# Shorter hand-off from normalisation to the transposed, modulated hi/lo operands: half-width release of the second row block and direct rounding out of PSUM

A Trainium2 kernel in raw Bass, reviewed for correctness before it was run.

## The reference

~~~python
import jax, jax.numpy as jnp
from jax import lax
import numpy as np
D_MODEL = 1024
BATCH = 1
SEQ = 256
DEPTH = 2
N_MIXERS = 3
Q_BLOCK = 128
ROPE_THETA = 500000.0
EPS = 1e-6
MAX_POS_OFFSET = 4096
SB_HEADS = 8
SB_HEAD_DIM = D_MODEL // SB_HEADS
MLA_HEADS = 8
MLA_Q_LORA = 256
MLA_KV_LORA = 128
MLA_NOPE_DIM = 128
MLA_ROPE_DIM = 64
MLA_V_DIM = D_MODEL // MLA_HEADS
DSA_HEADS = 8
DSA_KV_HEADS = 2
DSA_HEAD_DIM = 128
DSA_ROT_DIM = DSA_HEAD_DIM // 4
IDX_HEADS = 8
IDX_DIM = 64
IDX_ROT_DIM = IDX_DIM // 4
DSA_TOPK_MAX = 256
DSA_IN_WIDTH = (DSA_HEADS * DSA_HEAD_DIM + 2 * DSA_KV_HEADS * DSA_HEAD_DIM
                + IDX_HEADS * IDX_DIM + IDX_DIM + IDX_HEADS)
D_FF = 2816
N_EXPERTS = 8
TOP_K = 2
D_FF_EXPERT = 1408
kernel_name = 'hybrid_sb_mla_dsa_moe_adaln'
def _n_layers_of(period, phase):
    return len(range(phase, DEPTH, period))
def _rmsnorm(x, g):
    xf = x.astype(jnp.float32)
    y = xf * lax.rsqrt(jnp.mean(xf * xf, axis=-1, keepdims=True) + EPS)
    return (y * g.astype(jnp.float32)).astype(x.dtype)
def _rope_tables(positions, rot_dim):
    inv_freq = ROPE_THETA ** (-jnp.arange(0, rot_dim, 2, dtype=jnp.float32) / rot_dim)
    ang = positions.astype(jnp.float32)[..., None] * inv_freq
    return jnp.cos(ang), jnp.sin(ang)
def _apply_rope(x, cos, sin):
    rot = 2 * cos.shape[-1]
    if x.ndim == 4:
        cos, sin = cos[:, :, None, :], sin[:, :, None, :]
    xr = x[..., :rot].astype(jnp.float32)
    x1, x2 = xr[..., :rot // 2], xr[..., rot // 2:]
    xr = jnp.concatenate([x1 * cos - x2 * sin, x2 * cos + x1 * sin], axis=-1).astype(x.dtype)
    return jnp.concatenate([xr, x[..., rot:]], axis=-1)
def _swiglu(h, w_gu, w_down):
    a, b = jnp.split(h @ w_gu, 2, axis=-1)
    return (jax.nn.silu(a) * b) @ w_down
def _stick_breaking(h, w_in, w_out):
    B, S, _ = h.shape
    q, k, v = jnp.split((h @ w_in).reshape(B, S, 3 * SB_HEADS, SB_HEAD_DIM), 3, axis=2)
    scale = SB_HEAD_DIM ** -0.5
    outs = []
    for start in range(0, S, Q_BLOCK):
        end = start + Q_BLOCK
        z = jnp.einsum('bqhd,bkhd->bhqk', q[:, start:end], k[:, :end]).astype(jnp.float32) * scale
        mask = jnp.arange(end)[None, :] < jnp.arange(start, end)[:, None]
        log_beta = jax.nn.log_sigmoid(z)
        log_fail = jnp.where(mask, jax.nn.log_sigmoid(-z), 0.0)
        tail = lax.cumsum(log_fail, axis=3, reverse=True) - log_fail
        a = jnp.where(mask, jnp.exp(log_beta + tail), 0.0)
        outs.append(jnp.einsum('bhqk,bkhd->bqhd', a.astype(v.dtype), v[:, :end]))
    o = jnp.concatenate(outs, axis=1).reshape(B, S, SB_HEADS * SB_HEAD_DIM)
    return o @ w_out
def _causal_softmax_attention(q, k, v, scale):
    S = q.shape[1]
    outs = []
    for start in range(0, S, Q_BLOCK):
        end = start + Q_BLOCK
        s = jnp.einsum('bqhd,bkhd->bhqk', q[:, start:end], k[:, :end]).astype(jnp.float32) * scale
        mask = jnp.arange(end)[None, :] <= jnp.arange(start, end)[:, None]
        p = jax.nn.softmax(jnp.where(mask, s, -jnp.inf), axis=-1)
        outs.append(jnp.einsum('bhqk,bkhd->bqhd', p.astype(v.dtype), v[:, :end]))
    return jnp.concatenate(outs, axis=1)
def _mla(h, cos, sin, w_in, g_q, w_q_up, g_kv, w_kv_up, w_out):
    B, S, _ = h.shape
    c_q, c_kv, k_rope = jnp.split(h @ w_in, [MLA_Q_LORA, MLA_Q_LORA + MLA_KV_LORA], axis=-1)
    q = (_rmsnorm(c_q, g_q) @ w_q_up).reshape(B, S, MLA_HEADS, MLA_NOPE_DIM + MLA_ROPE_DIM)
    q_nope, q_rope = jnp.split(q, [MLA_NOPE_DIM], axis=-1)
    kv = (_rmsnorm(c_kv, g_kv) @ w_kv_up).reshape(B, S, MLA_HEADS, MLA_NOPE_DIM + MLA_V_DIM)
    k_nope, v = jnp.split(kv, [MLA_NOPE_DIM], axis=-1)
    q_rope = _apply_rope(q_rope, cos, sin)
    k_rope = _apply_rope(k_rope, cos, sin)
    q = jnp.concatenate([q_nope, q_rope], axis=-1)
    k = jnp.concatenate([k_nope, jnp.broadcast_to(k_rope[:, :, None, :], (B, S, MLA_HEADS, MLA_ROPE_DIM))], axis=-1)
    o = _causal_softmax_attention(q, k, v, (MLA_NOPE_DIM + MLA_ROPE_DIM) ** -0.5)
    return o.reshape(B, S, MLA_HEADS * MLA_V_DIM) @ w_out
def _dsa(h, cos_a, sin_a, cos_i, sin_i, w_in, g_kidx, w_out):
    B, S, _ = h.shape
    widths = [DSA_HEADS * DSA_HEAD_DIM, DSA_KV_HEADS * DSA_HEAD_DIM, DSA_KV_HEADS * DSA_HEAD_DIM,
              IDX_HEADS * IDX_DIM, IDX_DIM]
    cuts = [int(i) for i in np.cumsum(widths)]
    q, k, v, q_idx, k_idx, w_idx = jnp.split(h @ w_in, cuts, axis=-1)
    q = _apply_rope(q.reshape(B, S, DSA_HEADS, DSA_HEAD_DIM), cos_a, sin_a)
    k = _apply_rope(k.reshape(B, S, DSA_KV_HEADS, DSA_HEAD_DIM), cos_a, sin_a)
    v = v.reshape(B, S, DSA_KV_HEADS, DSA_HEAD_DIM)
    q_idx = _apply_rope(q_idx.reshape(B, S, IDX_HEADS, IDX_DIM), cos_i, sin_i)
    k_idx = _apply_rope(_rmsnorm(k_idx, g_kidx), cos_i, sin_i)
    w_idx = w_idx.astype(jnp.float32) * (IDX_HEADS ** -0.5)
    n_sel = min(DSA_TOPK_MAX, S // 4)
    group = DSA_HEADS // DSA_KV_HEADS
    gather = jax.vmap(lambda t, i: t[i])
    outs = []
    for start in range(0, S, Q_BLOCK):
        end = start + Q_BLOCK
        n_keys = min(S, max(end, n_sel))
        q_pos = jnp.arange(start, end)
        logits = jnp.einsum('bqhd,bkd->bqhk', q_idx[:, start:end], k_idx[:, :n_keys]).astype(jnp.float32) * IDX_DIM ** -0.5
        score = jnp.einsum('bqhk,bqh->bqk', jax.nn.relu(logits), w_idx[:, start:end])
        score = jnp.where(jnp.arange(n_keys)[None, None, :] <= q_pos[None, :, None], score, -jnp.inf)
        _, sel = lax.top_k(score, n_sel)
        valid = sel <= q_pos[None, :, None]
        k_sel = gather(k, sel)
        v_sel = gather(v, sel)
        qg = q[:, start:end].reshape(B, Q_BLOCK, DSA_KV_HEADS, group, DSA_HEAD_DIM)
        s = jnp.einsum('bqgnd,bqkgd->bqgnk', qg, k_sel).astype(jnp.float32) * DSA_HEAD_DIM ** -0.5
        p = jax.nn.softmax(jnp.where(valid[:, :, None, None, :], s, -jnp.inf), axis=-1)
        o = jnp.einsum('bqgnk,bqkgd->bqgnd', p.astype(v.dtype), v_sel)
        outs.append(o.reshape(B, Q_BLOCK, DSA_HEADS * DSA_HEAD_DIM))
    return jnp.concatenate(outs, axis=1) @ w_out
def _moe(h, w_router, b_router, w_gu, w_down):
    logits = (h @ w_router).astype(jnp.float32) + b_router.astype(jnp.float32)
    top_vals, top_idx = lax.top_k(logits, TOP_K)
    top_w = jax.nn.softmax(top_vals, axis=-1)
    gates = jnp.sum(jax.nn.one_hot(top_idx, N_EXPERTS, dtype=jnp.float32) * top_w[..., None], axis=-2)
    out = jnp.zeros_like(h)
    for e in range(N_EXPERTS):
        out = out + gates[..., e:e + 1].astype(h.dtype) * _swiglu(h, w_gu[e], w_down[e])
    return out
def setup_inputs(seed: int = 0) -> dict:
    key = jax.random.key(seed)
    keys = iter(jax.random.split(key, 40))
    def nrm(shape, scale):
        return jax.random.normal(next(keys), shape, jnp.float32) * scale
    def gain(shape):
        return 1.0 + nrm(shape, 0.02)
    d = D_MODEL
    n_a, n_b, n_c = _n_layers_of(N_MIXERS, 0), _n_layers_of(N_MIXERS, 1), _n_layers_of(N_MIXERS, 2)
    n_dense, n_moe = _n_layers_of(2, 0), _n_layers_of(2, 1)
    x = nrm((BATCH, SEQ, d), 1.0)
    c = nrm((BATCH, d), 1.0)
    offset = jax.random.randint(next(keys), (BATCH, 1), 0, MAX_POS_OFFSET, dtype=jnp.int32)
    positions = offset + jnp.arange(SEQ, dtype=jnp.int32)[None, :]
    return {
        'x': x,
        'c': c,
        'positions': positions,
        'ada_w': nrm((DEPTH, d, 6 * d), 0.5 * d ** -0.5),
        'ada_b': nrm((DEPTH, 6 * d), 0.02),
        'norm_g': gain((DEPTH, 4, d)),
        'sb_w_in': nrm((n_a, d, 3 * SB_HEADS * SB_HEAD_DIM), d ** -0.5),
        'sb_w_out': nrm((n_a, SB_HEADS * SB_HEAD_DIM, d), (SB_HEADS * SB_HEAD_DIM) ** -0.5),
        'mla_w_in': nrm((n_b, d, MLA_Q_LORA + MLA_KV_LORA + MLA_ROPE_DIM), d ** -0.5),
        'mla_g_q': gain((n_b, MLA_Q_LORA)),
        'mla_w_q_up': nrm((n_b, MLA_Q_LORA, MLA_HEADS * (MLA_NOPE_DIM + MLA_ROPE_DIM)), MLA_Q_LORA ** -0.5),
        'mla_g_kv': gain((n_b, MLA_KV_LORA)),
        'mla_w_kv_up': nrm((n_b, MLA_KV_LORA, MLA_HEADS * (MLA_NOPE_DIM + MLA_V_DIM)), MLA_KV_LORA ** -0.5),
        'mla_w_out': nrm((n_b, MLA_HEADS * MLA_V_DIM, d), (MLA_HEADS * MLA_V_DIM) ** -0.5),
        'dsa_w_in': nrm((n_c, d, DSA_IN_WIDTH), d ** -0.5),
        'dsa_g_kidx': gain((n_c, IDX_DIM)),
        'dsa_w_out': nrm((n_c, DSA_HEADS * DSA_HEAD_DIM, d), (DSA_HEADS * DSA_HEAD_DIM) ** -0.5),
        'ffn_w_gu': nrm((n_dense, d, 2 * D_FF), d ** -0.5),
        'ffn_w_down': nrm((n_dense, D_FF, d), D_FF ** -0.5),
        'moe_w_router': nrm((n_moe, d, N_EXPERTS), d ** -0.5),
        'moe_b_router': nrm((n_moe, N_EXPERTS), 0.01),
        'moe_w_gu': nrm((n_moe, N_EXPERTS, d, 2 * D_FF_EXPERT), d ** -0.5),
        'moe_w_down': nrm((n_moe, N_EXPERTS, D_FF_EXPERT, d), D_FF_EXPERT ** -0.5),
    }
def reference(x, c, positions, ada_w, ada_b, norm_g, sb_w_in, sb_w_out, mla_w_in, mla_g_q,
              mla_w_q_up, mla_g_kv, mla_w_kv_up, mla_w_out, dsa_w_in, dsa_g_kidx, dsa_w_out,
              ffn_w_gu, ffn_w_down, moe_w_router, moe_b_router, moe_w_gu, moe_w_down):
    cond = jax.nn.silu(c)
    cos_m, sin_m = _rope_tables(positions, MLA_ROPE_DIM)
    cos_a, sin_a = _rope_tables(positions, DSA_ROT_DIM)
    cos_i, sin_i = _rope_tables(positions, IDX_ROT_DIM)
    counters = [0, 0, 0]
    for layer in range(DEPTH):
        mod = (cond @ ada_w[layer] + ada_b[layer])[:, None, :]
        sh_m, sc_m, g_m, sh_f, sc_f, g_f = jnp.split(mod, 6, axis=-1)
        gn = norm_g[layer]
        h = _rmsnorm(x, gn[0]) * (1.0 + sc_m) + sh_m
        kind = layer % N_MIXERS
        j = counters[kind]
        counters[kind] += 1
        if kind == 0:
            y = _stick_breaking(h, sb_w_in[j], sb_w_out[j])
        elif kind == 1:
            y = _mla(h, cos_m, sin_m, mla_w_in[j], mla_g_q[j], mla_w_q_up[j], mla_g_kv[j],
                     mla_w_kv_up[j], mla_w_out[j])
        else:
            y = _dsa(h, cos_a, sin_a, cos_i, sin_i, dsa_w_in[j], dsa_g_kidx[j], dsa_w_out[j])
        x = x + g_m * _rmsnorm(y, gn[1])
        h = _rmsnorm(x, gn[2]) * (1.0 + sc_f) + sh_f
        f = layer // 2
        if layer % 2 == 0:
            y = _swiglu(h, ffn_w_gu[f], ffn_w_down[f])
        else:
            y = _moe(h, moe_w_router[f], moe_b_router[f], moe_w_gu[f], moe_w_down[f])
        x = x + g_f * _rmsnorm(y, gn[3])
    return x
_drawn_inputs = setup_inputs
def setup_inputs(seed=0):
    import zlib
    import numpy as np
    out = dict(_drawn_inputs(seed))
    spreads = {}
    factors = {'mla_g_q': 5.632, 'mla_g_kv': 3.383, 'moe_b_router': 3.139}
    for name, (base, spread) in spreads.items():
        noise = np.random.default_rng([zlib.crc32(name.encode()), seed]).standard_normal(out[name].shape)
        drawn = base * np.exp(spread * noise) if base else spread * noise
        out[name] = __import__('jax').numpy.asarray(drawn.astype(out[name].dtype))
    for name, factor in factors.items():
        out[name] = (out[name] * factor).astype(out[name].dtype)
    return out
~~~

## The kernel before

This version passed the check below.

Parts that the change does not touch are left out, as marked.

~~~python
from contextlib import ExitStack
import concourse.bass as bass
from concourse import mybir
F32 = mybir.dt.float32
F32R = mybir.dt.float32r
I32 = mybir.dt.int32
ALU = mybir.AluOpType
ACT = mybir.ActivationFunctionType
AX = mybir.AxisListType
P = 128
T = 256
TC = T // P
D = 1024
DC = D // P
EPS = 1e-6
SB_H = 8
FF = 2816
FG = FF // 256
FC = FF // P
MLA_H = 8
QL, KVL, NOPE, ROPE = 256, 128, 128, 64
HR = ROPE // 2
MLA_IN = QL + KVL + ROPE
QW = NOPE + ROPE
KVW = 2 * P
E = 8
EF = 1408
EFC = EF // P
EW = (4, 4, 3)
EG = len(EW)
ED = (EFC + 1) // 2
VISITS = 2 * E
LW = 96
CAP = P
R = 6
PIECE = 2048
FAR = 2.0 ** 100
MAGIC = 12582912.0
TWO_PI = 6.283185307179586
PI_A, PI_B = 6.28125, 0.0019350051879882812
PI_C = TWO_PI - PI_A - PI_B
PI_MAX = 3.1415925
QKV_ORDER = ((0, 0), (1, 0), (2, 0), (0, 1), (1, 1), (2, 1), (3, 0), (3, 1), (4, 0), (4, 1), (5, 0), (5, 1))
QK_DONE = tuple(QKV_ORDER.index((g, 1)) + 1 for g in range(4))
COND_ROW = 20
NROWS = 21
def trunk(nc, x_d, c_d, pos_d, ada_w, ada_b, norm_g, sb_w_in, sb_w_out, mla_w_in, mla_g_q, mla_w_q_up,
# ... lines 48 to 99 left out
    NG = 4 * EG
    NK = NG + ED
# ... lines 102 to 119 left out
    with ctx:
# ... lines 121 to 253 left out
        NB = 3
        m_hi = w_hi + [sb("m_hi2", [P, PIECE], F32R, at=acc_at + 8192)]
        m_lo = w_lo + [sb("m_lo2", [P, PIECE], F32R, at=acc_at + 16384)]
        x_rows = nc.dram_tensor("x_rows", [(VISITS + 1) * P, D], F32, kind="Internal").ap()
        y_rows = nc.dram_tensor("y_rows", [(VISITS + 1) * P, D], F32, kind="Internal").ap()
        assert base + 45056 <= nc.sbuf_usable_end, (base, nc.sbuf_usable_end)
        ps = ctx.enter_context(nc.psum_tensor("ps", [P, 8, 512], F32))
        def sem(name):
            return ctx.enter_context(nc.semaphore(name))
        landed = [sem(f"landed{r}") for r in range(R)]
        s_x, s_rows, s_small, s_out = sem("s_x"), sem("s_rows"), sem("s_small"), sem("s_out")
        freed = sem("freed")
        hi_done = sem("hi_done")
        used = sem("used")
        consts, idn, turn_ok = sem("consts"), sem("idn"), sem("turn_ok")
        s_lat = sem("s_lat")
        c0_done = sem("c0_done")
        freqT, freq_ok = sem("freqT"), sem("freq_ok")
        rowsT = sem("rowsT")
        cols_ok = sem("cols_ok")
        gated_0 = sem("gated_0")
        y6_ok, out_half = sem("y6_ok"), sem("out_half")
        sqa_done, base_ok, gated_ok = sem("sqa_done"), sem("base_ok"), sem("gated_ok")
        cond_ok, ada_half, x47_ok, acc_ok = sem("cond_ok"), sem("ada_half"), sem("x47_ok"), sem("acc_ok")
        mod_mm, mod_ok = sem("mod_mm"), sem("mod_ok")
        gate_mm, gate_ok, bias_in = sem("gate_mm"), sem("gate_ok"), sem("bias_in")
        s_gain = [sem(f"s_gain{w}") for w in range(2)]
        ss_done, root_done, eps_ok = sem("ss_done"), sem("root_done"), sem("eps_ok")
        rstd_done = sem("rstd_done")
        x_done = sem("x_done")
        xhat_done = sem("xhat_done")
        tr_done = sem("tr_done")
        t_done, t_act, hThi, hTlo = sem("t_done"), sem("t_act"), sem("hThi"), sem("hTlo")
        kr_read, qr_read, e_x01, macc_a = sem("kr_read"), sem("qr_read"), sem("e_x01"), sem("macc_a")
        ev_qkv, v_c0 = sem("ev_qkv"), sem("v_c0")
        z_mm, ln_ok, sp_ok, sphi, splo = sem("z_mm"), sem("ln_ok"), sem("sp_ok"), sem("sphi"), sem("splo")
        tail_mm, a_ok, pv_mm, ev_v, unseen_ok = (sem("tail_mm"), sem("a_ok"), sem("pv_mm"), sem("ev_v"),
                                                 sem("unseen_ok"))
        oT_hi, oT_lo = sem("oT_hi"), sem("oT_lo")
        sil_ok, hid_ok = sem("sil_ok"), sem("hid_ok")
        gThi, gTlo = sem("gThi"), sem("gTlo")
        trig_a, trig_ok = sem("trig_a"), sem("trig_ok")
        trig_mm, trigT_ok = sem("trig_mm"), sem("trigT_ok")
        lat_q, cT_ok, cThi, cTlo, sq_ok = sem("lat_q"), sem("cT_ok"), sem("cThi"), sem("cTlo"), sem("sq_ok")
        kt_ok, swr_ok = sem("kt_ok"), sem("swr_ok")
        sum_mm, root_kv_ok, qs_ok = sem("sum_mm"), sem("root_kv_ok"), sem("qs_ok")
        kra_ok, kr_mm, kr_ok = sem("kra_ok"), sem("kr_mm"), sem("kr_ok")
        qr_up, qra_ok, qr_mm, qr_ok = sem("qr_up"), sem("qra_ok"), sem("qr_mm"), sem("qr_ok")
        q_up_mm, qT_ok, k_up_mm, kT_a, kT_d = sem("q_up_mm"), sem("qT_ok"), sem("k_up_mm"), sem("kT_a"), sem("kT_d")
        v_mm, v_a, v_d, pad_ok = sem("v_mm"), sem("v_a"), sem("v_d"), sem("pad_ok")
        s_mm, smax_ok, exp_ok, prob_ok, pT_mm, pT_d, pT_a = (sem("s_mm"), sem("smax_ok"), sem("exp_ok"), sem("prob_ok"),
                                                             sem("pT_mm"), sem("pT_d"), sem("pT_a"))
        xr_mm, xr_a, xr_d, bias_mm, bias_ok, mod_r = (sem("xr_mm"), sem("xr_a"), sem("xr_d"), sem("bias_mm"),
                                                      sem("bias_ok"), sem("mod_r"))
        lg_mm, wt_a, wt_ok, member_ok, pos_mm, visit_ok = (sem("lg_mm"), sem("wt_a"), sem("wt_ok"),
                                                           sem("member_ok"), sem("pos_mm"), sem("visit_ok"))
        row_ok, s_rows_x, s_xe, comb_ok = sem("row_ok"), sem("s_rows_x"), sem("s_xe"), sem("comb_ok")
        s_blank = sem("s_blank")
# ... lines 312 to 325 left out
        per_visit = [total[r] - before_visits[r] for r in range(R)]
        mod_no = {part: n + 1 for n, part in enumerate(((0, 0), (0, 1), (0, 2), (0, 3), (1, 0), (1, 1), (3, 0), (2, 0), (2, 1), (3, 1)))}
        t_before = (0, 4, 7)
        h_before = (0, 8, 14)
        def wait_piece(eng, n):
# ... lines 331 to 339 left out
        def paired_piece(n, third, q):
            if third == 2:
                seg = 4 + q // 4
                return ring[n % R][:, :].rearrange("p (k n) -> p k n", k=2), acc[:, seg * D:(seg + 1) * D]
            half = slice(512 * (q // 4), 512 * (q // 4) + 512)
            return (ring[n % R][:, :].rearrange("p (k s n) -> p k s n", k=2, s=2),
                    acc[:, 0:2 * D].rearrange("p (s n) -> p s n", s=2)[:, :, half])
        def chain(eng, step_sem):
            count = [0]
# ... lines 349 to 387 left out
        def _(pool):
# ... lines 389 to 421 left out
            for n in (1, 2, 3):
                gate_bias(n)
            pool.wait_ge(mod_ok, mod_no[2, 1])
            pool.wait_ge(hTlo, 20)
            for n in range(2):
                half = slice(ROPE * (1 - n), ROPE * (2 - n))
                pool.memset(krT[half, n, :], 0.0).then_inc(pad_ok, 1)
                pool.wait_ge(pad_ok, n + 1)
            pool.iota(slot_no[:, :], pattern=[[1, P]], base=0, channel_multiplier=0,
                      allow_small_or_imprecise_dtypes=True).then_inc(consts, 1)
            pool.wait_ge(s_blank, 32)
            pool.wait_ge(xhat_done, TC * 4)
            pool.wait_ge(row_ok, 1)
            for r in range(2):
                for c in range(TC):
                    n = TC * r + c
                    pool.indirect_dma_start(x_rows, bass.IndirectOffsetOnAxis(ap=row_in[:, n:n + 1], axis=0),
                                            xhat[:, c, :], None).then_inc(s_rows_x, 16)
            pool.wait_ge(s_rows_x, 16 * 2 * TC)
            pool.wait_ge(visit_ok, 1)
# ... lines 442 to 459 left out
            pool.wait_ge(comb_ok, 1)
            pool.tensor_tensor(xhat[:, 0, :], macc[:, 0, :], gate[1][:, :], ALU.mult).then_inc(gated_0, 1)
        @block.scalar
        def _(act):
# ... lines 464 to 484 left out
            def root(u, c, width=D):
                act.wait_ge(ss_done, TC * u + c + 1)
                act.activation(rstd[:, u, c:c + 1], ssq[:, u, c:c + 1], ACT.Sqrt, scale=1.0 / width,
                               bias=eps[:, 0:1]).then_inc(root_done, 1)
            def branch_squares(u, q, b0, m, out=junk, halves=range(TC)):
                for c in range(TC):
                    if c == 0:
                        act.wait_ge(c0_done, (q + 1) // 2)
                    else:
                        act.wait_ge(used, m + 1)
                    squares(q, c, ps[:, b0 + 2 * c:b0 + 2 * c + 2, :], out)
                    root(q, c)
                for c in halves:
                    act.wait_ge(x_done, TC * x_norm[u] + c + 1)
                    squares(u, c, x[:, c, :], out)
                    root(u, c)
            def early_squares(i, q, b0, m, out):
                act.wait_ge(used, m)
                act.wait_ge(ss_done, TC * q)
                for c in range(TC):
                    if 2 * i + c:
                        act.wait_ge(sqa_done, 2 * i + c)
                    act.activation(out[:, 0:512], ps[:, b0 + 2 * c, :], ACT.Square, accum_out=ssq_a[:, i, c:c + 1])\
                        .then_inc(sqa_done, 1)
                act.wait_ge(sqa_done, 2 * i + TC)
                act.activation(base_a[:, i, :], ssq_a[:, i, :], ACT.Identity, scale=1.0 / D, bias=eps[:, 0:1])\
                    .then_inc(base_ok, 1)
            def late_squares(i, q, b0, m, out):
                act.wait_ge(base_ok, i + 1)
                for c in range(TC):
# ... lines 515 to 518 left out
                    act.wait_ge(ss_done, TC * q + c)
                    act.activation(out[:, 512:1024], ps[:, b0 + 2 * c + 1, :], ACT.Square, accum_out=ssq[:, q, c:c + 1])\
                        .then_inc(ss_done, 1)
                    act.wait_ge(ss_done, TC * q + c + 1)
                    act.activation(rstd[:, q, c:c + 1], ssq[:, q, c:c + 1], ACT.Sqrt, scale=1.0 / D,
                                   bias=base_a[:, i, c:c + 1]).then_inc(root_done, 1)
            def new_squares(u, i, out, halves=range(TC)):
                act.wait_ge(sqa_done, 2 * i + TC)
                for c in halves:
                    act.wait_ge(x_done, TC * x_norm[u] + c + 1)
                    squares(u, c, x[:, c, :], out)
                    root(u, c)
            x_norm = {2: 0, 4: 1, 6: 2}
            warmed = [0]
            def warm(func):
                act.activation(warm_out[:, warmed[0]:warmed[0] + 1], ones[0:1, 0:1], func)
                warmed[0] += 1
            def copy_later_rows():
                for b in range(2):
                    act.wait_ge(tr_done, 3 + b)
                    act.activation(t32[:, 4 + 2 * b:6 + 2 * b, :].rearrange("p k t -> p (k t)"), ps[:, 6 + b, :], ACT.Copy)\
                        .then_inc(x47_ok, 1)
            def modulated_hi(v, b0=0, first_half=True, second_half=True):
                def modulate(k):
                    act.wait_ge(tr_done, 4 * v + k // 2 + 1)
                    if v == 0 and k >= 4:
                        act.wait_ge(x47_ok, 2)
                        act.wait_ge(mod_ok, mod_no[0, 3])
                        rows_T = t32[:, k, :]
                    else:
                        act.wait_ge(mod_ok, mod_no[v, 1])
                        rows_T = ps[:, b0 + k // 2, (k % 2) * T:(k % 2 + 1) * T]
                    return act.activation(t32[:, k, :], rows_T, ACT.Identity,
                                          scale=scale[:, v, k:k + 1], bias=shift[:, v, k:k + 1])
                def upper(k0, k1):
                    act.activation(hT_hi[:, k0:k1, :], t32[:, k0:k1, :], ACT.Copy).then_inc(hThi, 1)
                if first_half:
                    modulated_first(v, modulate, upper)
                if second_half and v == 0:
                    modulate(6)
                    act.wait_ge(t_done, 3)
                    upper(4, 5)
                    modulate(7).then_inc(t_act, 1)
                    act.wait_ge(t_done, 4)
                    upper(5, 6)
                    act.wait_ge(t_act, 3)
                    upper(6, 7)
                    upper(7, 8)
                elif second_half:
                    modulate(4)
                    modulate(5).then_inc(t_act, 1)
                    act.wait_ge(t_act, 3 * v + 3)
                    upper(4, 6)
                    act.wait_ge(t_done, t_before[v] + 3)
                    upper(6, 8)
            def modulated_first(v, modulate, upper):
                modulate(2).then_inc(t_act, 1)
                for k in range(2):
                    act.wait_ge(t_done, t_before[v] + k + 1)
                    upper(k, k + 1)
                act.wait_ge(t_act, 3 * v + 1)
                upper(2, 3)
                modulate(3).then_inc(t_act, 1)
                act.wait_ge(t_act, 3 * v + 2)
                upper(3, 4)
            def head_hi(g):
                act.wait_ge(pv_mm, g + 1)
                act.activation(hT_hi[:, 4 * g:4 * g + 4, :].rearrange("p h t -> p (h t)"),
                               ps[:, 2 * g:2 * g + 2, :].rearrange("p b n -> p (b n)"), ACT.Copy).then_inc(oT_hi, 1)
            act.wait_ge(consts, 1)
            warm(ACT.Silu)
            act.wait_ge(cols_ok, 1)
            act.activation(cond[:, :], cols[:, :, COND_ROW], ACT.Silu).then_inc(cond_ok, 1)
            warm(ACT.Sqrt)
            act.wait_ge(s_x, 16)
            for c in range(TC):
                squares(0, c, x[:, c, :])
            act.wait_ge(eps_ok, 1)
            for c in range(TC):
                root(0, c)
            for c in range(TC):
                act.wait_ge(rstd_done, c + 1)
                act.activation(xhat[:, c, :], x[:, c, :], ACT.Copy, scale=rstd[:, 0, c:c + 1]).then_inc(xhat_done, 1)
            act.dma_start(wr[:, :, :], w_router[0].rearrange("(k p) n -> p k n", p=P)).then_inc(s_small, 16)
            act.dma_start(br[:, :], b_router).then_inc(s_small, 16)
            hi(0)
            copy_later_rows()
            modulated_hi(0, 4, second_half=False)
            hi(1)
            hi(2)
            hi(3)
            modulated_hi(0, first_half=False)
# ... lines 611 to 614 left out
            def stick_fail(g):
                act.wait_ge(z_mm, g + 1)
                link(act.activation(flat(g), scored(g), ACT.Abs))
                link(act.activation(flat(g), flat(g), ACT.Exp, scale=-1.0))
            def stick_log(g):
                act.activation(flat(g), flat(g), ACT.Ln, bias=1.0).then_inc(ln_ok, 1)
            def stick_upper(g):
                act.wait_ge(z_mm, 2)
# ... lines 623 to 629 left out
            for g in range(4):
# ... lines 631 to 634 left out
                for b in range(2):
                    act.activation(qkT[:, h + 2 * b:h + 2 * b + 2, s * T:(s + 1) * T],
                                   ps[:, 2 * g + b, :].rearrange("p (a t) -> p a t", a=2), ACT.Copy,
                                   scale=(float(P) ** -0.5 if s == 0 else 1.0)).then_inc(ev_qkv, 1)
                if g == 2:
                    act.wait_ge(trig_a, 1)
# ... lines 641 to 654 left out
            M = first["sb_out"]
# ... lines 656 to 668 left out
            M = first["gu"]
# ... lines 670 to 682 left out
            M = first["down"]
# ... lines 684 to 690 left out
            M = first["mla_in"]
# ... lines 692 to 707 left out
            act.wait_ge(sum_mm, 1)
            act.activation(root_kv[:, :], ps[:, 0, 0:T], ACT.Sqrt, scale=1.0 / KVL, bias=eps[:, 0:1]).then_inc(root_kv_ok, 1)
            act.activation(qs[:, :], ps[:, 0, T:T + TC], ACT.Sqrt, scale=float(QW) / QL, bias=eps[:, 1:2]).then_inc(qs_ok, 1)
            hi(M + 4)
            act.wait_ge(cT_ok, 2)
# ... lines 713 to 730 left out
            M = first["mla_out"]
            warm(ACT.Exp)
            hi(M + 1)
            def exps(u):
                act.wait_ge(smax_ok, u + 1)
                for h in (2 * u, 2 * u + 1):
                    g, a = divmod(h, 4)
                    act.activation(prob[g][:, a, 0, :], ps[:, h, 0:P], ACT.Exp, scale=qs[:, 0:1],
                                   bias=nmax[:, g, 0, a:a + 1], accum_out=psum_p[:, g, 0, a:a + 1]).then_inc(exp_ok, 1)
                    act.activation(prob[g][:, a, 1:3, :], ps[:, h, P:3 * P].rearrange("p (b n) -> p b n", b=2), ACT.Exp,
                                   scale=qs[:, 1:2], bias=nmax[:, g, 1, a:a + 1],
# ... lines 742 to 747 left out
            def pair_hi(u):
                act.wait_ge(pv_mm, 2 + u + 1)
                act.activation(hT_hi[:, 2 * u:2 * u + 2, :], ps[:, 2 * u:2 * u + 2, 0:T], ACT.Copy).then_inc(oT_hi, 1)
            for u in range(4):
                exps(u)
# ... lines 753 to 777 left out
            for c in range(TC):
                act.wait_ge(rstd_done, TC * 6 + c + 1)
                act.activation(xhat[:, c, :], x[:, c, :], ACT.Copy, scale=rstd[:, 6, c:c + 1]).then_inc(xhat_done, 1)
            ehi(0, 1)
            warm(ACT.Exp)
# ... lines 783 to 851 left out
            for c in range(TC):
                act.activation(macc[:, c, :], y_of[:, 0, c, :], ACT.Copy, scale=wt[:, 0, c:c + 1]).then_inc(macc_a, 1)
            for a in range(2):
                if a == 0:
# ... lines 856 to 864 left out
            for c in range(TC):
                for h in range(2):
                    act.wait_ge(out_half, 2 * c + h + 1)
                    half = slice(512 * h, 512 * h + 512)
                    act.dma_start(out_d[0, c * P:(c + 1) * P, half], x[:, c, half]).then_inc(s_out, 16)
            act.wait_ge(s_out, 64)
        @block.vector
        def _(dve):
# ... lines 873 to 882 left out
            def ada(count):
                for _ in range(count):
                    n = pieces[0]
                    assert stream[n][0] == "ada"
                    layer, third, k = stream[n][1]
                    if layer == 0 and third == 2:
                        ada_pair()
                        continue
# ... lines 891 to 898 left out
                                                 ALU.add).then_inc(freed, 1)
            pairs = [0]
            def ada_pair():
                n = pieces[0]
                layer, third, q = stream[n][1]
                assert stream[n][0] == "ada" and layer == 0 and third != 1
                pieces[0] += 1
                piece, dst = paired_piece(n, third, q)
                wait_piece(dve, n)
                for a in range(2):
                    k = 2 * (q % 4) + a
                    if k == 0:
                        ins = dve.tensor_scalar(dst, piece[:, 0], cond[:, 0:1], None, ALU.mult)
                    else:
                        if a == 0:
                            dve.wait_ge(freed, n)
                        else:
                            dve.wait_ge(ada_half, pairs[0])
                        ins = dve.scalar_tensor_tensor(dst, piece[:, a], cond[:, k:k + 1], dst, ALU.mult, ALU.add)
                    ins.then_inc(freed if a else ada_half, 1)
                    pairs[0] += 1 - a
            def inverse_root(u, c):
                dve.wait_ge(root_done, TC * u + c + 1)
                dve.reciprocal(rstd[:, u, c:c + 1], rstd[:, u, c:c + 1]).then_inc(rstd_done, 1)
            def rms(u, c):
                inverse_root(u, c)
                dve.wait_ge(rstd_done, TC * u + c + 1)
            def normalise(u, halves=range(TC)):
                for c in halves:
                    rms(u, c)
                    dve.tensor_scalar(xhat[:, c, :], x[:, c, :], rstd[:, u, c:c + 1], None, ALU.mult)\
                        .then_inc(xhat_done, 1)
            def modulated(v, b0=0, first_half=True, second_half=True):
                def modulate(k):
                    dve.wait_ge(tr_done, 4 * v + k // 2 + 1)
                    if v == 0 and k >= 4:
                        dve.wait_ge(x47_ok, 2)
                        rows_T = t32[:, k, :]
                    else:
                        rows_T = ps[:, b0 + k // 2, (k % 2) * T:(k % 2 + 1) * T]
                    return dve.tensor_scalar(t32[:, k, :], rows_T, scale[:, v, k:k + 1], shift[:, v, k:k + 1], ALU.mult,
                                             ALU.add)
                def lower(n, k0, k1):
                    dve.wait_ge(hThi, h_before[v] + n + 1)
                    dve.tensor_tensor(hT_lo[:, k0:k1, :], t32[:, k0:k1, :], hT_hi[:, k0:k1, :].bitcast(F32),
                                      ALU.subtract).then_inc(hTlo, 1)
                if first_half:
                    for k in range(2):
                        modulate(k).then_inc(t_done, 1)
                    for k in range(4):
                        lower(k, k, k + 1)
                if second_half and v == 0:
                    for k in (4, 5):
                        modulate(k).then_inc(t_done, 1)
                    for k in range(4, 8):
                        lower(k, k, k + 1)
                elif second_half:
                    modulate(6)
                    modulate(7).then_inc(t_done, 1)
                    lower(4, 4, 6)
                    lower(5, 6, 8)
            def mod_shift(v, b, at=0):
                l, w = divmod(v, 2)
                dve.wait_ge(mod_mm, mod_no[v, 0])
                dve.tensor_tensor(shift[:, v, :], ps[:, b, at:at + DC], cols[:, :, bias_row(l, 3 * w)], ALU.add)\
                    .then_inc(mod_ok, 1)
            def mod_scale(v, b, at=0):
                l, w = divmod(v, 2)
                dve.wait_ge(mod_mm, mod_no[v, 1])
                link(dve.tensor_tensor(scale[:, v, :], ps[:, b, at + DC:at + 2 * DC], cols[:, :, bias_row(l, 3 * w + 1)],
                                       ALU.add))
                dve.scalar_tensor_tensor(scale[:, v, :], scale[:, v, :], 1.0, cols[:, :, 12 + 4 * l + 2 * w],
                                         ALU.add, ALU.mult).then_inc(mod_ok, 1)
                dve.wait_ge(mod_ok, mod_no[v, 1])
            def mod_cols(v, b):
                dve.wait_ge(mod_mm, mod_no[v, 1])
                mod_shift(v, b)
                mod_scale(v, b)
            def gate_rows(n, b0):
                l, w = gates[n]
                dve.wait_ge(s_gain[w], 16 * (l + 1))
                dve.wait_ge(gate_mm, n + 1)
                g = gate[w][:, :].rearrange("p (a b) -> p a b", a=2)
                dve.tensor_tensor(g, ps[:, b0:b0 + 2, :], g, ALU.mult).then_inc(gate_ok, 1)
            def residual(q, u, srcs, w, halves=range(TC)):
                for c in halves:
                    rms(u, c)
                    dst, g = xhat[:, c, :], gate[w][:, :]
                    if len(srcs[c].shape) == 3:
                        dst, g = (a.rearrange("p (a b) -> p a b", a=2) for a in (dst, g))
                    link(dve.scalar_tensor_tensor(dst, srcs[c], rstd[:, u, c:c + 1], g, ALU.mult, ALU.mult))
                    dve.tensor_tensor(x[:, c, :], x[:, c, :], xhat[:, c, :], ALU.add).then_inc(x_done, 1)
                    dve.wait_ge(x_done, TC * q + c + 1)
            def gated(i, q, c, h, b0, w):
                if h == 0:
                    dve.wait_ge(sqa_done, 2 * i + c + 1)
                else:
                    dve.wait_ge(ss_done, TC * q + c + 1)
                half = slice(512 * h, 512 * h + 512)
                dve.tensor_tensor(xhat[:, c, half], ps[:, b0 + 2 * c + h, :], gate[w][:, half], ALU.mult).then_inc(gated_ok, 1)
            def settle(i, n, q, c):
                rms(q, c)
                dve.wait_ge(gated_ok, 4 * i + TC + c + 1)
                dve.scalar_tensor_tensor(x[:, c, :], xhat[:, c, :], rstd[:, q, c:c + 1], x[:, c, :], ALU.mult,
                                         ALU.add).then_inc(x_done, 1)
                dve.wait_ge(x_done, TC * n + c + 1)
            def gated_residual(i, n, q, b0, w):
                dve.wait_ge(gate_ok, 2 * i + 1)
                for c in range(TC):
                    gated(i, q, c, 0, b0, w)
                for c in range(TC):
                    gated(i, q, c, 1, b0, w)
                    settle(i, n, q, c)
            def head_lo(g):
                dve.wait_ge(oT_hi, g + 1)
                out, hi = (t[:, 4 * g:4 * g + 4, :].rearrange("p h t -> p (h t)") for t in (hT_lo, hT_hi))
                dve.tensor_tensor(out, ps[:, 2 * g:2 * g + 2, :].rearrange("p b n -> p (b n)"), hi.bitcast(F32),
                                  ALU.subtract).then_inc(oT_lo, 1)
# ... lines 1017 to 1028 left out
            def mod_half(a, sums):
                part = slice(4 * a, 4 * a + 4)
                dve.wait_ge(mod_mm, mod_no[0, 2 * a + 1])
                dve.tensor_tensor(shift[:, 0, part], sums[0], cols[:, part, bias_row(0, 0)], ALU.add).then_inc(mod_ok, 1)
                link(dve.tensor_tensor(scale[:, 0, part], sums[1], cols[:, part, bias_row(0, 1)], ALU.add))
                dve.scalar_tensor_tensor(scale[:, 0, part], scale[:, 0, part], 1.0, cols[:, part, 12], ALU.add, ALU.mult)\
                    .then_inc(mod_ok, 1)
                dve.wait_ge(mod_ok, mod_no[0, 2 * a + 1])
            ada_pair()
            for c in range(TC):
# ... lines 1039 to 1118 left out
            M = first["sb_out"]
# ... lines 1120 to 1136 left out
            M = first["gu"]
# ... lines 1138 to 1154 left out
            M = first["down"]
# ... lines 1156 to 1164 left out
            M = first["mla_in"]
# ... lines 1166 to 1218 left out
            M = first["mla_out"]
# ... lines 1220 to 1252 left out
            def pair_lo(u):
                dve.wait_ge(oT_hi, 2 + u + 1)
                dve.tensor_tensor(hT_lo[:, 2 * u:2 * u + 2, :], ps[:, 2 * u:2 * u + 2, 0:T],
                                  hT_hi[:, 2 * u:2 * u + 2, :].bitcast(F32), ALU.subtract).then_inc(oT_lo, 1)
            row_max(0)
            lo(M + 1)
# ... lines 1259 to 1423 left out
            for c in range(TC):
                rms(7, c)
                if c == 0:
                    dve.wait_ge(gated_0, 1)
                for h in range(2):
                    half = slice(512 * h, 512 * h + 512)
                    dve.scalar_tensor_tensor(x[:, c, half], xhat[:, c, half], rstd[:, 7, c:c + 1], x[:, c, half], ALU.mult,
                                             ALU.add).then_inc(out_half, 1)
            assert pieces[0] == N0
        @block.tensor
        def _(pe):
# ... lines 1435 to 1438 left out
            def product(m, k0, groups, a_hi, a_lo, begin, end, signal_c0=None, second_half=None):
# ... lines 1440 to 1445 left out
                for c in range(TC):
                    if c == 1 and second_half is not None:
                        pe.wait_ge(*second_half)
                    for c0, cn, out in groups:
                        for k in range(kc):
                            ins = three(out(c), a_hi[:, k0 + k, c * P:(c + 1) * P], a_lo[:, k0 + k, c * P:(c + 1) * P],
                                        bh[:, k, c0:c0 + cn], bl[:, k, c0:c0 + cn],
                                        begin and k == 0, end and k == kc - 1)
                    if signal_c0 is not None and c == 0:
                        ins.then_inc(signal_c0, 1)
                ins.then_inc(used, 1)
            def product_T(m, k0, b0, begin, end, v=None, half_way=None, by_k=False, behind_third=None):
                pe.wait_ge(freed, no_of[m] + 1)
                bh = w_hi[m % 2][:, :].rearrange("p (k n) -> p k n", k=4)
                bl = w_lo[m % 2][:, :].rearrange("p (k n) -> p k n", k=4)
                def one(f, k):
                    o = ps[:, b0 + f // 2, (f % 2) * T:(f % 2 + 1) * T]
                    w_h, w_l = bh[:, k, f * P:(f + 1) * P], bl[:, k, f * P:(f + 1) * P]
                    pe.matmul(o, w_h, hT_hi[:, k0 + k, :], start=(begin and k == 0 and f % 2 == 0), stop=False,
                              skip_group_check=True)
                    pe.matmul(o, w_h, hT_lo[:, k0 + k, :], start=False, stop=False, skip_group_check=True)
                    return pe.matmul(o, w_l, hT_hi[:, k0 + k, :], start=False, stop=(end and k == 3 and f % 2 == 1),
                                     skip_group_check=True)
                if v is not None and (k0 == 0 or by_k):
                    for k in range(4):
                        pe.wait_ge(hTlo, h_before[v] + (k + 1 if k0 == 0 else 5 + k if v == 0 else 5 + k // 2))
                        for f in range(4):
                            ins = one(f, k)
                else:
                    for f in range(4):
                        if f == 3 and behind_third is not None:
                            behind_third()
                        for k in range(4):
                            if v is not None and f == 0 and k % 2 == 0:
                                pe.wait_ge(hTlo, h_before[v] + 5 + k // 2)
                            ins = one(f, k)
                        if f == 1 and half_way is not None:
                            ins.then_inc(half_way, 1)
                ins.then_inc(used, 1)
            def keep_clock(n, b=7):
                for _ in range(n):
                    pe.matmul(ps[:, b, 0:P], ones[:, :], ones[:, :], start=True, stop=True)
            def transpose_xhat(v, b0=0, between=None):
                for c in range(TC):
                    if c and between is not None:
                        keep_clock(*between)
                    pe.wait_ge(xhat_done, TC * v + c + 1)
                    for b in range(4):
                        for a in range(2):
                            k = 2 * b + a
                            ins = pe.transpose(ps[:, b0 + b, a * T + c * P:a * T + (c + 1) * P],
                                               xhat[:, c, k * P:(k + 1) * P], ident[:, :])
                        if c + 1 == TC:
                            ins.then_inc(tr_done, 1)
            def mod_columns(v, b, parts=range(2), at=0, width=1):
                l, w = divmod(v, 2)
                for s in parts:
                    for k in range(DC):
                        ins = pe.matmul(ps[:, b, at + s * DC + k:at + s * DC + k + width],
                                        acc[:, (3 * w + s) * D + k * P:(3 * w + s) * D + (k + 1) * P],
                                        ones[:, 0:width], start=True, stop=True)
                    ins.then_inc(mod_mm, 1)
            def gate_spread(n, b0, parts=range(2)):
                s = 3 * gates[n][1] + 2
                pe.wait_ge(bias_in, 16 * (n + 1))
                for a in parts:
                    ins = pe.matmul(ps[:, b0 + a, :], ones[:, :], acc[:, s * D + a * 512:s * D + (a + 1) * 512],
                                    start=True, stop=True)
                if a == 1:
                    ins.then_inc(gate_mm, 1)
            def ada_ready(l, thirds):
                pe.wait_ge(freed, ada_no[(l, thirds, DC - 1)] + 1)
            def bank(base_, step):
                return lambda c: ps[:, base_ + step * c, :]
            pe.wait_ge(idn, 1)
            pe.wait_ge(consts, 10)
# ... lines 1522 to 1623 left out
            M = first["sb_out"]
# ... lines 1625 to 1642 left out
            M = first["gu"]
# ... lines 1644 to 1650 left out
            M = first["down"]
# ... lines 1652 to 1661 left out
            pe.wait_ge(hid_ok, FG)
            pe.wait_ge(mod_ok, mod_no[3, 0])
            mod_columns(2, 0, (0,), width=P)
            gate_spread(2, 2)
# ... lines 1666 to 1673 left out
            transpose_xhat(2, 4)
            pe.wait_ge(mod_ok, mod_no[2, 1])
            keep_clock(4, 0)
            pe.wait_ge(trigT_ok, 1)
            M = first["mla_in"]
# ... lines 1679 to 1764 left out
            M = first["mla_out"]
# ... lines 1766 to 1788 left out
            pe.wait_ge(oT_lo, 4)
            pe.wait_ge(mod_ok, mod_no[3, 1])
            out_half(0, 0)
            values(3)
# ... lines 1793 to 1835 left out
            keep_clock(5, 6)
            pe.wait_ge(xhat_done, TC * 4)
            for c in range(TC):
                pe.wait_ge(sel0_ok, c + 1)
# ... lines 1840 to 1941 left out
def kernel(**inputs):
# ... lines 1943 to 1947 left out
    def given(name, a):
        a = np.ascontiguousarray(a)
        arrays["in_" + name] = a
        args.append(nc.dram_tensor("in_" + name, a.shape, mybir.dt.from_np(a.dtype), kind="ExternalInput").ap())
# ... lines 1952 to 1992 left out
    out = nc.dram_tensor("out", (1, T, D), F32, kind="ExternalOutput").ap()
# ... lines 1994 to 1996 left out
~~~

## The change

The change shortens the path from a finished residual to the first matmuls of the next stage. VectorE now normalises the second row block in two 512-column halves, so that TensorE can begin transposing the first half while the second is still being scaled. ScalarE makes the first four slices of `hT_hi` straight from the transposed rows in PSUM, with scale and bias fused, instead of waiting for an fp32 copy in `t32` and rounding that. VectorE still forms `hT_lo` from `t32`, and now starts each slice as soon as both of its inputs exist.

~~~diff
--- before.py
+++ after.py
@@ -280,9 +280,9 @@
         s_gain = [sem(f"s_gain{w}") for w in range(2)]
         ss_done, root_done, eps_ok = sem("ss_done"), sem("root_done"), sem("eps_ok")
         rstd_done = sem("rstd_done")
         x_done = sem("x_done")
-        xhat_done = sem("xhat_done")
+        xhat_done, xhat_half = sem("xhat_done"), sem("xhat_half")
         tr_done = sem("tr_done")
         t_done, t_act, hThi, hTlo = sem("t_done"), sem("t_act"), sem("hThi"), sem("hTlo")
         kr_read, qr_read, e_x01, macc_a = sem("kr_read"), sem("qr_read"), sem("e_x01"), sem("macc_a")
         ev_qkv, v_c0 = sem("ev_qkv"), sem("v_c0")
@@ -552,9 +552,9 @@
                                           scale=scale[:, v, k:k + 1], bias=shift[:, v, k:k + 1])
                 def upper(k0, k1):
                     act.activation(hT_hi[:, k0:k1, :], t32[:, k0:k1, :], ACT.Copy).then_inc(hThi, 1)
                 if first_half:
-                    modulated_first(v, modulate, upper)
+                    modulated_first(v, b0, modulate)
                 if second_half and v == 0:
                     modulate(6)
                     act.wait_ge(t_done, 3)
                     upper(4, 5)
@@ -570,18 +570,19 @@
                     act.wait_ge(t_act, 3 * v + 3)
                     upper(4, 6)
                     act.wait_ge(t_done, t_before[v] + 3)
                     upper(6, 8)
-            def modulated_first(v, modulate, upper):
-                modulate(2).then_inc(t_act, 1)
-                for k in range(2):
-                    act.wait_ge(t_done, t_before[v] + k + 1)
-                    upper(k, k + 1)
-                act.wait_ge(t_act, 3 * v + 1)
-                upper(2, 3)
-                modulate(3).then_inc(t_act, 1)
-                act.wait_ge(t_act, 3 * v + 2)
-                upper(3, 4)
+            def modulated_first(v, b0, modulate):
+                def turned_upper(k):
+                    act.wait_ge(tr_done, 4 * v + k // 2 + 1)
+                    act.wait_ge(mod_ok, mod_no[v, 1])
+                    act.activation(hT_hi[:, k, :], ps[:, b0 + k // 2, (k % 2) * T:(k % 2 + 1) * T], ACT.Identity,
+                                   scale=scale[:, v, k:k + 1], bias=shift[:, v, k:k + 1]).then_inc(hThi, 1)
+                turned_upper(0)
+                turned_upper(1)
+                for k in range(2, 4):
+                    modulate(k).then_inc(t_act, 1)
+                    turned_upper(k)
             def head_hi(g):
                 act.wait_ge(pv_mm, g + 1)
                 act.activation(hT_hi[:, 4 * g:4 * g + 4, :].rearrange("p h t -> p (h t)"),
                                ps[:, 2 * g:2 * g + 2, :].rearrange("p b n -> p (b n)"), ACT.Copy).then_inc(oT_hi, 1)
@@ -922,13 +923,16 @@
                 dve.reciprocal(rstd[:, u, c:c + 1], rstd[:, u, c:c + 1]).then_inc(rstd_done, 1)
             def rms(u, c):
                 inverse_root(u, c)
                 dve.wait_ge(rstd_done, TC * u + c + 1)
-            def normalise(u, halves=range(TC)):
-                for c in halves:
-                    rms(u, c)
-                    dve.tensor_scalar(xhat[:, c, :], x[:, c, :], rstd[:, u, c:c + 1], None, ALU.mult)\
-                        .then_inc(xhat_done, 1)
+            def normalise(u):
+                rms(u, 0)
+                dve.tensor_scalar(xhat[:, 0, :], x[:, 0, :], rstd[:, u, 0:1], None, ALU.mult).then_inc(xhat_done, 1)
+                rms(u, 1)
+                for h in range(2):
+                    half = slice(512 * h, 512 * h + 512)
+                    dve.tensor_scalar(xhat[:, 1, half], x[:, 1, half], rstd[:, u, 1:2], None, ALU.mult)\
+                        .then_inc(xhat_done if h else xhat_half, 1)
             def modulated(v, b0=0, first_half=True, second_half=True):
                 def modulate(k):
                     dve.wait_ge(tr_done, 4 * v + k // 2 + 1)
                     if v == 0 and k >= 4:
@@ -944,9 +948,12 @@
                                       ALU.subtract).then_inc(hTlo, 1)
                 if first_half:
                     for k in range(2):
                         modulate(k).then_inc(t_done, 1)
-                    for k in range(4):
+                        dve.wait_ge(t_done, t_before[v] + k + 1)
+                        lower(k, k, k + 1)
+                    for k in range(2, 4):
+                        dve.wait_ge(t_act, 3 * v + k - 1)
                         lower(k, k, k + 1)
                 if second_half and v == 0:
                     for k in (4, 5):
                         modulate(k).then_inc(t_done, 1)
@@ -1488,10 +1495,15 @@
             def transpose_xhat(v, b0=0, between=None):
                 for c in range(TC):
                     if c and between is not None:
                         keep_clock(*between)
-                    pe.wait_ge(xhat_done, TC * v + c + 1)
+                    if v and c:
+                        pe.wait_ge(xhat_half, v)
+                    else:
+                        pe.wait_ge(xhat_done, TC * v + c + 1)
                     for b in range(4):
+                        if v and c and b == 2:
+                            pe.wait_ge(xhat_done, TC * v + c + 1)
                         for a in range(2):
                             k = 2 * b + a
                             ins = pe.transpose(ps[:, b0 + b, a * T + c * P:a * T + (c + 1) * P],
                                                xhat[:, c, k * P:(k + 1) * P], ident[:, :])
~~~

## The check

The check is the build for the chip, then a run in the instruction-level simulator with its race detector on. The run must end, and the outputs must be finite and agree with the reference within bounds. The ways it can end:

A. it passes
B. a data race: two accesses to the same memory (SBUF, PSUM or DRAM) that nothing orders, a PSUM bank conflict among them
C. a semaphore race: a wait that different increments can meet, or an increment or clear that is not ordered with a wait and can change what the wait sees
D. deadlock or hang: instructions wait on each other for ever, whether the build finds the cycle, the simulator stops, or the run times out
E. NaN or inf turns up in an output or on the way
F. wrong values: finite, but they differ from the reference by more than the check allows
G. a read of memory that was never written or still holds another tile's data, or an access out of bounds
H. the build refuses the kernel: no space, an operand or instruction that the hardware rules do not allow, or a check of the builder such as low-precision accumulation
I. the chip stops the program with an error

## The review, before the run

**Half-width normalise.** `normalise` still increments `xhat_done` twice per call: once for c=0, and once for c=1 at h=1. The later waits, up to `pool.wait_ge(xhat_done, TC * 4)`, therefore keep their meaning.

`xhat_half` rises once per call. PE waits for 1 at v=1 and 2 at v=2. At c=1, blocks b=0,1 read columns 0..511, which is exactly the h=0 write. Block b=2 waits for `xhat_done` at 2v+2 before columns 512..1023. v=0 keeps the old wait, because ScalarE writes `xhat` there.

A call `transpose_xhat(3, …)` would hang, since ScalarE makes that `xhat` and never raises `xhat_half`. The tables `t_before` and `h_before` have only three entries, and the MoE path waits on `xhat_done` directly, so such a call looks absent. `normalise` also lost its `halves` argument, and its callers are out of view.

**Semaphore counts.**
- `hThi`: four increments from `turned_upper`, then four (v=0) or two. This matches `h_before = (0, 8, 14)`.
- `t_act`: `modulate(2)`, `modulate(3)` and one later increment make three per v. The new waits `3 * v + k - 1` are 3v+1 and 3v+2, as needed.
- `t_done`: 4 then 3, matching `t_before = (0, 4, 7)`. VectorE's new waits on its own writes are right.
- Each of these has a single incrementing engine, so no wait can be met by the wrong party.

**Deadlock.** `turned_upper` needs only `tr_done` and `mod_ok`. VectorE's `lower(0)` before `modulate(1)` needs only `turned_upper(0)`. No cycle appears.

**SBUF hazards.** `lower` reads `t32[:, 2:4]` behind `t_act` and `hT_hi` behind `hThi`. ScalarE overwrites old `hT_hi` behind `tr_done`. PE reaches that only after its earlier matmuls, and those had waited on VectorE's `hTlo` or `oT_lo`. This is safe.

**Numerics.** The high part comes from one fused multiply-add. For k=0,1 the fp32 value comes from a VectorE multiply then add. `lo` is taken against the actual `hT_hi`, so the pair still sums to `t32`. This is harmless.

**PSUM, the doubtful place.** The old code divided the transposed rows by bank. VectorE read k=0,1 (bank b0) and ScalarE read k=2,3 (bank b0+1). For v>0, ScalarE then took bank b0+2 and VectorE bank b0+3. ScalarE made `hT_hi` for k=0,1 from `t32` in SBUF after `t_done`, so it never touched bank b0.

Now `turned_upper(0)` and `turned_upper(1)` read `ps[:, b0 + k // 2, …]` with k//2 = 0. VectorE's `modulate(0)` and `modulate(1)` read that same bank on all 128 partitions.

Both engines are released by the same `tr_done >= 4*v + 1`, and `mod_ok` only says that `scale` is ready. Nothing makes `modulate(0)` wait for `turned_upper(0)`, or the reverse. Waiting for `hThi` in `lower(0)` puts `modulate(1)` after `turned_upper(0)`, but leaves it unordered with `turned_upper(1)`.

Each read covers 256 fp32 columns. By the Trainium skill's cycle table that is about (120+256)/0.96 ≈ 390 ns on VectorE and (172+256)/1.2 ≈ 360 ns on ScalarE. With a common release they overlap almost entirely.

The Trainium skill's PSUM page counts a ScalarE read against a VectorE read of one bank and quadrant as a collision, even though neither writes. The rest of the kernel respects this. `gated` waits for `sqa_done` or `ss_done` before reading a bank that ScalarE is squaring, although it uses no result of that square. A detector that ignores read-against-read pairs would let the change through.

**Least trusted:** `turned_upper(0)` and `turned_upper(1)` against VectorE's `modulate(0)` and `modulate(1)` on bank b0.

A 0.23, B 0.66, C 0.02, D 0.03, E 0.01, F 0.02, G 0.01, H 0.01, I 0.01

Forecast: B

## The result

The version failed with a data race.

~~~text
PsumBankConflict: PSUM bank conflict (core 0): Activation READ(ps) and the earlier DVE READ(ps) both use PSUM bank 4, partitions 0-31, and nothing orders them: the earlier instruction is DVE instruction #23 and engine Activation is only synchronized with DVE instructions through #21. Two engines may not access one 2048-byte PSUM bank within the same 32-partition quadrant at the same time, reads included and whether or not their bytes overlap (here partitions 0-127 on DVE and 0-127 on Activation): the bank is one single-ported RAM per partition and the hardware does not arbitrate. On trn2 the NEFF runs to completion and NRT reports TRAINIUM_NC_ERROR_TYPE_PSUM_COLLISION (NRT_EXEC_COMPLETED_WITH_ERR, code 1004), a colliding read can return corrupted data and a colliding Activation or DVE write is mostly dropped; measured for every pairing of a PE write, an Activation read or write and a DVE read or write in one block, clean across quadrants and across banks. Order the two with a semaphore wait, or put them on different banks. (neuron-cc's scheduler fences such pairs, in a pass concourse does not run; Tile serializes the accesses to each PSUM bank.)
Prior Instruction I-1773 : DVE TensorScalarPtr wait:S[tr_done]>=1 out=[dt.float32@t32_121_set:[[2048, 128], [1, 256]]] in=[dt.float32@ps_set+2048:[[4096, 128], [1, 256]], dt.float32@scale_79_set:[[32, 128], [1, 1]], dt.float32@shift_78_set:[[32, 128], [1, 1]]] op0=AluOpType.mult reverse0=False op1=AluOpType.add reverse1=False apply_transpose=False is_tensor_scalar_addr=False is_scalar_tensor_tensor=False is_tensor_tensor_scan=False negate_second_output=False  update:S[t_done]++1
Current Instruction I-887 : ACT Activation wait:S[mod_ok]>=2 out=[dt.float32r@hT_hi_61_set:[[2048, 128], [1, 256]]] in=[dt.float32@ps_set+2048:[[4096, 128], [1, 256]], dt.float32@shift_78_set:[[32, 128], [1, 1]], dt.float32@scale_79_set:[[32, 128], [1, 1]], 0] func=ActivationFunctionType.Identity  update:S[hThi]++1
~~~

## The repair

A later version passed the same check. Against the failing version:

~~~diff
--- before.py
+++ after.py
@@ -547,47 +547,45 @@
                         rows_T = t32[:, k, :]
                     else:
                         act.wait_ge(mod_ok, mod_no[v, 1])
                         rows_T = ps[:, b0 + k // 2, (k % 2) * T:(k % 2 + 1) * T]
                     return act.activation(t32[:, k, :], rows_T, ACT.Identity,
                                           scale=scale[:, v, k:k + 1], bias=shift[:, v, k:k + 1])
                 def upper(k0, k1):
                     act.activation(hT_hi[:, k0:k1, :], t32[:, k0:k1, :], ACT.Copy).then_inc(hThi, 1)
                 if first_half:
-                    modulated_first(v, b0, modulate)
+                    modulated_first(v, modulate, upper)
                 if second_half and v == 0:
                     modulate(6)
                     act.wait_ge(t_done, 3)
                     upper(4, 5)
                     modulate(7).then_inc(t_act, 1)
                     act.wait_ge(t_done, 4)
                     upper(5, 6)
                     act.wait_ge(t_act, 3)
                     upper(6, 7)
                     upper(7, 8)
                 elif second_half:
                     modulate(4)
                     modulate(5).then_inc(t_act, 1)
                     act.wait_ge(t_act, 3 * v + 3)
                     upper(4, 6)
                     act.wait_ge(t_done, t_before[v] + 3)
                     upper(6, 8)
-            def modulated_first(v, b0, modulate):
-                def turned_upper(k):
-                    act.wait_ge(tr_done, 4 * v + k // 2 + 1)
-                    act.wait_ge(mod_ok, mod_no[v, 1])
-                    act.activation(hT_hi[:, k, :], ps[:, b0 + k // 2, (k % 2) * T:(k % 2 + 1) * T], ACT.Identity,
-                                   scale=scale[:, v, k:k + 1], bias=shift[:, v, k:k + 1]).then_inc(hThi, 1)
-                turned_upper(0)
-                turned_upper(1)
-                for k in range(2, 4):
-                    modulate(k).then_inc(t_act, 1)
-                    turned_upper(k)
+            def modulated_first(v, modulate, upper):
+                modulate(2).then_inc(t_act, 1)
+                act.wait_ge(t_done, t_before[v] + 2)
+                upper(1, 2)
+                act.wait_ge(t_act, 3 * v + 1)
+                upper(2, 3)
+                modulate(3).then_inc(t_act, 1)
+                act.wait_ge(t_act, 3 * v + 2)
+                upper(3, 4)
             def head_hi(g):
                 act.wait_ge(pv_mm, g + 1)
                 act.activation(hT_hi[:, 4 * g:4 * g + 4, :].rearrange("p h t -> p (h t)"),
                                ps[:, 2 * g:2 * g + 2, :].rearrange("p b n -> p (b n)"), ACT.Copy).then_inc(oT_hi, 1)
             act.wait_ge(consts, 1)
             warm(ACT.Silu)
             act.wait_ge(cols_ok, 1)
             act.activation(cond[:, :], cols[:, :, COND_ROW], ACT.Silu).then_inc(cond_ok, 1)
             warm(ACT.Sqrt)
@@ -941,24 +939,24 @@
                     else:
                         rows_T = ps[:, b0 + k // 2, (k % 2) * T:(k % 2 + 1) * T]
                     return dve.tensor_scalar(t32[:, k, :], rows_T, scale[:, v, k:k + 1], shift[:, v, k:k + 1], ALU.mult,
                                              ALU.add)
                 def lower(n, k0, k1):
                     dve.wait_ge(hThi, h_before[v] + n + 1)
                     dve.tensor_tensor(hT_lo[:, k0:k1, :], t32[:, k0:k1, :], hT_hi[:, k0:k1, :].bitcast(F32),
                                       ALU.subtract).then_inc(hTlo, 1)
                 if first_half:
-                    for k in range(2):
-                        modulate(k).then_inc(t_done, 1)
-                        dve.wait_ge(t_done, t_before[v] + k + 1)
-                        lower(k, k, k + 1)
-                    for k in range(2, 4):
-                        dve.wait_ge(t_act, 3 * v + k - 1)
+                    modulate(0).then_inc(t_done, 1)
+                    dve.wait_ge(t_done, t_before[v] + 1)
+                    dve.tensor_copy(hT_hi[:, 0, :], t32[:, 0, :]).then_inc(hThi, 1)
+                    lower(0, 0, 1)
+                    modulate(1).then_inc(t_done, 1)
+                    for k in range(1, 4):
                         lower(k, k, k + 1)
                 if second_half and v == 0:
                     for k in (4, 5):
                         modulate(k).then_inc(t_done, 1)
                     for k in range(4, 8):
                         lower(k, k, k + 1)
                 elif second_half:
                     modulate(6)
                     modulate(7).then_inc(t_done, 1)
~~~

## Which parts matter

Each of these was run through the same check:

- only the part of the repair at lines 950 to 955 (from `for k in range(2):`) of the failing version: failed with a data race, as before
- the repair without its part at lines 950 to 955 (from `for k in range(2):`) of the failing version: deadlocked ("DeadlockException: Deadlock detected! / simulate(): machine quiescent with 44 timeline(s) still parked — deadlock: /   core 0 I-1758: parked on SemWait { wait: SyncWait { sync_type: semaphore, id: 149, ant_name: Some("hThi"), wait_mode: sem_ge_imm, wait_value: Some(1), wait_reg: None }, receive_overhead_ns: 7 }")

## Why

**The lines.** The fault is in the new `modulated_first`. It calls `turned_upper(0)` and `turned_upper(1)`, and each reads `ps[:, b0 + k // 2, (k % 2) * T:(k % 2 + 1) * T]`. With k = 0 or 1, `k // 2` is 0, so ScalarE reads bank `b0`. VectorE's `modulate(0)` and `modulate(1)` read the same bank across the same 128 partitions.

**The tool's pair.** The call `modulated_hi(0, 4, second_half=False)` sets v = 0 and b0 = 4. Bank 4 starts at fp32 element 4 × 512 = 2048, which is the `ps_set+2048` in both operands. The VectorE instruction has `wait:S[tr_done]>=1` and `update:S[t_done]++1`, and its `t32` output has no offset. That is `modulate(0)`. The ScalarE instruction has `wait:S[mod_ok]>=2`, where `mod_no[0, 1]` is 2, and writes `hT_hi` without an offset. That is `turned_upper(0)`.

**Why nothing orders them.** Both engines wait for the same transposes. `mod_ok` says only that the shift and scale columns are ready, and VectorE raises it before `modulate(0)`. This fits the report that ScalarE "is only synchronized with DVE instructions through #21" while the read is #23. The wait on `hThi` in `lower(0)` comes after `modulate(0)` in VectorE's code, so it cannot order `modulate(0)` itself. `turned_upper` has no wait on `t_done`.

The version before had no such pair. ScalarE made those two slices from `t32` in SBUF after `t_done`, and of the first two banks it read only `b0 + 1`.

**The repair.** The ScalarE part removes `turned_upper`, so ScalarE again reads only bank `b0 + 1` in the first half. This cures the fault: the second reader of bank `b0` is gone. The VectorE part supplies slice 0 of `hT_hi` with `tensor_copy` from `t32`, which is SBUF. It raises `hThi` there, and only then runs `lower(0)` and `modulate(1)`.

The runs of parts agree. The VectorE part alone still fails with a data race, because `turned_upper` remains. The ScalarE part alone deadlocks on `hThi` at value 1, which is the wait of `lower(0)` at v = 0. In the failing version's VectorE code `modulate(0)` comes first, then `lower(0)`, then `modulate(1)`. ScalarE's first increment of `hThi` is now in `upper(1, 2)`, behind `t_done >= 2`. The second `t_done` comes from `modulate(1)`, which stands behind the parked `lower(0)`. So VectorE waits for ScalarE and ScalarE waits for VectorE. The VectorE part is therefore needed only because this ScalarE part no longer makes slice 0.

Dropping VectorE's `t_act` waits is safe in the repair. `upper(2, 3)` and `upper(3, 4)` wait for `t_act` before they raise the `hThi` that `lower` needs.

**Not involved.** `xhat_half`, the two-half `normalise` and the changed waits of `transpose_xhat` remain in the version that passed. `turned_upper(2)` and `turned_upper(3)` read bank `b0 + 1`, which VectorE does not read in this half.

**Not settled.** The run stopped at the first pair. By the code, `turned_upper(1)` is also unordered with `modulate(0)` and `modulate(1)`, and v = 1 and 2 have the same shape, but no run shows these. The text of the race in the first partial run is not printed. A smaller repair would be `act.wait_ge(t_done, t_before[v] + k + 1)` at the head of `turned_upper(0)` and `turned_upper(1)`. The reads would then alternate, since `modulate(1)` already follows `lower(0)`; this was not run.

## On a chip

Yes, whenever the two reads overlap in time. By the Trainium skill's PSUM page, a ScalarE read and a VectorE read of one bank and quadrant collide on trn2: the run ends with status 1004 and the readers mostly get wrong data, which here would enter `t32` or `hT_hi`. How much these two reads would overlap on a chip is not shown by any run.

## The review in hindsight

The review named the fault and the right letter. The deciding step was to list which engine read which bank before the change ("VectorE read k=0,1 (bank b0) and ScalarE read k=2,3 (bank b0+1)") and then to put `k // 2 = 0` into the new reads. It also saw that the shared `tr_done` releases both engines and that `mod_ok` does not order the two reads, that nothing makes `modulate(0)` wait for `turned_upper(0)` or the reverse, and that the `hThi` wait in `lower(0)` puts `modulate(1)` behind `turned_upper(0)` but not in any order with `turned_upper(1)`.

There is no real flaw in the argument. The review kept 0.23 for a pass, partly on the thought that a detector might ignore two reads; the tool's message says "reads included". It could also have put a number on the bank: the printed call `modulated_hi(0, 4, second_half=False)` makes it bank 4, the one the tool reported. Its conclusions that the semaphore counts and the half-width hand-off were sound fit the repair, which kept the latter unchanged.

## What to carry to other kernels

When a change makes an engine read PSUM directly instead of an SBUF copy, write down the bank of each read for every engine, before and after. Two reads of one bank and quadrant by ScalarE and VectorE need a semaphore between them, even when neither uses the other's result. A shared wait on the producer releases both readers and does not order them. When such a read is taken out again, check which engine now raises the semaphore it used to raise: half of this repair alone ended in a deadlock.
